# A change to a kernel

A Trainium2 kernel in raw Bass. Each change is traced through the code before it is run; then its result is given, and at the end why.

## The inputs

From the reference program:

~~~python
D_MODEL = 2048
BATCH = 1
SEQ = 256
DEPTH = 2
D_MIX = D_MODEL
HEAD_DIM = 128
N_HEADS_A = 8
N_HEADS_B = 8
D_A = N_HEADS_A * HEAD_DIM
D_B = N_HEADS_B * HEAD_DIM
IDX_HEADS = 16
IDX_DIM = 64
TOPK_MAX = 256
Q_BLOCK = 128
RET_CHUNK = 128
N_BUCKETS = 32
MAX_EXACT = 16
MAX_DISTANCE = 128
ROPE_BASE = 10000.0
EPS = 1e-6
IN_SIZES = (D_A, HEAD_DIM, HEAD_DIM, D_A, IDX_HEADS * IDX_DIM, IDX_DIM, IDX_HEADS, D_B, D_B, D_B, D_B)
N_IN = 2 * D_A + 2 * HEAD_DIM + IDX_HEADS * IDX_DIM + IDX_DIM + IDX_HEADS + 4 * D_B
DEPTH_2 = 1
CHUNK = 64
N_META = 16
SB_HEADS = 8
FOX_HEADS = 8
SB_WIDTH = SB_HEADS * HEAD_DIM
FOX_WIDTH = FOX_HEADS * HEAD_DIM
MIX_WIDTH = SB_WIDTH + FOX_WIDTH
C_IN = 3 * SB_WIDTH + 4 * FOX_WIDTH + FOX_HEADS
PEER_HEADS = 8
PEER_TOPK = 16
N_KEYS = 128
N_EXPERTS = N_KEYS * N_KEYS
D_KEY = 256
PEER_BLOCK = 128
_drawn_inputs = setup_inputs
def setup_inputs(seed=0):
    out = dict(first_inputs(seed))
    for name, value in second_inputs(seed + 1).items():
        if name != "x":
            out[name + "_2"] = value
    return out
def setup_inputs(seed=0):
    import zlib
    import numpy as np
    out = dict(_drawn_inputs(seed))
    spreads = {}
    factors = {'q_norm_gain': 6.737,
     'k_norm_gain': 6.798,
     'ret_norm_gain': 2.79,
     'fox_q_gain_2': 4.65,
     'fox_k_gain_2': 4.994,
     'sb_out_gain_2': 8.072,
     'fox_out_gain_2': 13.626,
     'norm_ffn_2': 7.933}
    for name, (base, spread) in spreads.items():
        noise = np.random.default_rng([zlib.crc32(name.encode()), seed]).standard_normal(out[name].shape)
        drawn = base * np.exp(spread * noise) if base else spread * noise
        out[name] = __import__('jax').numpy.asarray(drawn.astype(out[name].dtype))
    for name, factor in factors.items():
        out[name] = (out[name] * factor).astype(out[name].dtype)
    return out
~~~

## The kernel

This version passes the check below. Parts that the changes do not touch are left out, as marked.

~~~python
from contextlib import ExitStack
import numpy as np
import concourse.bass as bass
from concourse import mybir
ALU = mybir.AluOpType
ACT = mybir.ActivationFunctionType
F32 = mybir.dt.float32
FR = mybir.dt.float32r
I32 = mybir.dt.int32
U32 = mybir.dt.uint32
AX = mybir.AxisListType.X
D = 2048
NK = 16
EPS = 1e-6
NEGV = -1.0e30
TAKEN = -3.0e38
SC = 128.0 ** -0.5
QA, KA, VA, GA, QI, KI, WI, QB, KB, VB, GB = (0, 1024, 1152, 1280, 2304, 3328, 3392, 3408, 4432, 5456, 6480)
GBP, FHP = (QI, 6144)
NP = 6488
SQ, SK, SV, FQ, FK, FV, FG, FL = (0, 1024, 2048, 3072, 4096, 5120, 6144, 7168)
MSK, MSV, MFK, MFV, MFL = (0, 1024, 2048, 3072, 4096)
ID, ONE, TRL, TRU, NTT, SM, NSM, INV, CUT, SEL, ROW, NCW = (0, 128, 256, 384, 512, 640, 768, 896, 976, 980, 996, 1000)
# ... lines 24 to 26 left out
def constants():
# ... lines 28 to 40 left out
    cw[:, CUT] = np.tile(np.array(cut, np.float32), 4)
# ... lines 42 to 51 left out
class Lane:
    def __init__(self, sem):
        self.sem, self.n, self.q, self.seen = sem, 0, [], {}
    def now(self):
        return (self.sem, self.n)
    def wait(self, *marks):
        for m in marks:
            if m is None or m[1] == 0 or self.seen.get(id(m[0]), 0) >= m[1]:
                continue
            self.seen[id(m[0])] = m[1]
            self.q.append(lambda e, m=m: e.wait_ge(m[0], m[1]))
    def do(self, fn, *marks):
        self.wait(*marks)
        self.n += 1
        self.q.append(lambda e, fn=fn: fn(e).then_inc(self.sem, 1))
        return self.now()
    def then(self, fn, *marks):
        return self.do(fn, *marks, self.now())
    def plain(self, fn, *marks):
        self.wait(*marks)
        self.q.append(fn)
    def dma(self, sem, cnt, fn, *marks):
        self.wait(*marks)
        cnt[0] += 16
        self.q.append(lambda e, fn=fn: fn(e).then_inc(sem, 16))
        return (sem, cnt[0])
def mixer_peer_program(nc, I, out):
    with ExitStack() as ctx:
        def sb(name, shape, dt=F32):
            return ctx.enter_context(nc.sbuf_tensor(name, shape, dt))
        def sem(name):
            return ctx.enter_context(nc.semaphore(name))
        V, A, T, G, S_ = (Lane(sem("l_" + n)) for n in ("v", "a", "t", "g", "s"))
        NS, NB = 4, 3
# ... lines 86 to 89 left out
        P = sb("P", [128, 2, NP])
# ... lines 91 to 93 left out
        U = sb("U", [128, 4104])
        TAB = sb("TAB", [128, 4224])
        S = sb("S", [128, 2560])
        SY = sb("SY", [128, 2560])
        CW = sb("CW", [128, NCW])
# ... lines 99 to 105 left out
        MI = sb("MI", [128, 1408])
        KIT = MI[:, 0:512].rearrange("p (a n) -> p a n", a=2)
        KAT, IW, NEG = MI[:, 512:768], MI[:, 768:1024], MI[:, 1024:1408]
        sm = sb("sm", [128, 88])
        smy = sb("smy", [128, 72])
        lf = sb("lf", [128, 3, 8])
        fcol = sb("fcol", [128, 2, 8])
        ident = CW[:, ID:ID + 128]
        ones = CW[:, ONE:ONE + 128]
        pp = [ctx.enter_context(nc.psum_tensor(f"pp{i}", [128, 512], F32)) for i in range(4)]
        side_bank, side_free = pp[3], [None]
        tp = [ctx.enter_context(nc.psum_tensor(f"tp{i}", [128, 1024], F32)) for i in range(2)]
        pp_free = [None] * 3
        tp_free = [[], []]
        tpn = [0]
        def pair():
            i = tpn[0] % 2
            tpn[0] += 1
            T.wait(*tp_free[i])
            return tp[i], i
        r_sem = [sem(f"s_r{i}") for i in range(NS)]
# ... lines 127 to 129 left out
        s_c, s_cn = sem("s_c"), [0]
        s_d, s_dn = sem("s_d"), [0]
        s_m, s_mn = [sem(f"s_m{j}") for j in range(3)], [[0], [0], [0]]
        s_o, s_on = sem("s_o"), [0]
        def load(src, shape):
            i = rn[0] % NS
            rn[0] += 1
            a, b = shape
            v = ring[:, i, 0:a * b].rearrange("p (a b) -> p a b", a=a)
            m = S_.dma(r_sem[i], r_cnt[i], lambda e: e.dma_start(v, src), *r_free[i])
            return v, m, i
        def mm(o, l, r, start, stop, *marks, skip=False, last=False):
            f = lambda e: e.matmul(o, l, r, start=start, stop=stop, skip_group_check=skip)
            if last:
                return T.do(f, *marks)
            T.plain(f, *marks)
        def tr(o, i, *marks, last=False, k=128):
            f = lambda e: e.transpose(o, i, ident[0:k, 0:k])
            if last:
                return T.do(f, *marks)
            T.plain(f, *marks)
        todo, other, side = [], [], []
        def step(q):
            while q:
                try:
                    next(q[0])
                    return
                except StopIteration:
                    q.pop(0)
        owed = [0.0, 0.0, 0.0]
        def pump(rates):
            for k, q in ((0, todo), (1, other), (2, side)):
                owed[k] += rates[k]
                while owed[k] >= 1:
                    step(q)
                    owed[k] -= 1
        def drain(q):
            while q:
                step(q)
        def act(o, i, f, *marks, **kw):
            return A.then(lambda e: e.activation(o, i, f, **kw), *marks)
        def tt(o, a, b, op, *marks):
            return V.then(lambda e: e.tensor_tensor(o, a, b, op), *marks)
        def ts(o, a, s1, s2, op0, op1, *marks):
            if s2 is None:
                return V.then(lambda e: e.tensor_scalar(o, a, s1, None, op0), *marks)
            return V.then(lambda e: e.tensor_scalar(o, a, s1, s2, op0, op1), *marks)
        def stt(o, a, s, b, op0, op1, *marks):
            return V.then(lambda e: e.scalar_tensor_tensor(out=o, in0=a, scalar=s, in1=b, op0=op0, op1=op1), *marks)
        def red(o, i, op, *marks):
            return V.then(lambda e: e.tensor_reduce(o, i, AX, op), *marks)
        def vcopy(o, i, *marks):
            return V.then(lambda e: e.tensor_copy(o, i), *marks)
        def recip(o, i, *marks):
            return V.then(lambda e: e.reciprocal(o, i), *marks)
        def rstd(o, ss, n, t1, t2, *marks):
            ts(t1, ss, 1.0 / n, EPS, ALU.mult, ALU.add, *marks)
            ts(o.bitcast(I32), t1.bitcast(I32), -0.5, 1597463007.0, ALU.mult, ALU.add)
            for _ in range(4):
                tt(t2, o, o, ALU.mult)
                stt(t2, t2, -0.5, t1, ALU.mult, ALU.mult)
                m = stt(o, t2, 1.5, o, ALU.add, ALU.mult)
            return m
        x_d = I["x"].rearrange("a (t p) d -> (a p) t d", p=128)
        A.dma(s_c, s_cn, lambda e: e.dma_start(CW[:, :], I["cw"]))
        stk = S[:, 0:128]
        stk2 = S[:, 128:256]
        r0 = 0
        for nm, nr in ROWS1:
            ap = I[nm]
            src = (ap if len(ap.shape) == 2 else ap.rearrange("(a n) -> a n", a=1)).rearrange("a (k p) -> (a k) p", p=128)
            A.dma(s_c, s_cn, lambda e, r=r0, n=nr, s=src: e.dma_start(stk[r:r + n, :], s))
            r0 += nr
        A.dma(s_c, s_cn, lambda e: e.dma_start(stk2[0:96, :], I["b_mod"].rearrange("a (k p) -> (a k) p", p=128)))
        posr = S[:, 1256:1512].bitcast(I32)
        posc = S[:, 1512:1514].bitcast(I32)
        poss = S[:, 1516:1580].bitcast(I32)
        rb, rb0 = S[:, 1584:1616], S[:, 1616:1648]
        A.dma(s_c, s_cn, lambda e: e.dma_start(posr, I["positions"][0, :].partition_broadcast(128)))
        for t in range(2):
            A.dma(s_c, s_cn, lambda e, t=t: e.dma_start(
                posc[:, t:t + 1], I["positions"][0, t * 128:(t + 1) * 128].rearrange("(p a) -> p a", a=1)))
        mz = V.then(lambda e: e.memset(S[:, 1584:1648], 0.0))
        for q in range(4):
            A.dma(s_c, s_cn, lambda e, q=q: e.dma_start(
                poss[32 * q:32 * q + 32, :], I["positions"][0, 64 * q:64 * q + 64].partition_broadcast(32)))
            A.dma(s_c, s_cn, lambda e, q=q: e.dma_start(
                rb[32 * q:32 * q + 32, 8 * q:8 * q + 8], I["rel_bias"]), mz)
            A.dma(s_c, s_cn, lambda e, q=q: e.dma_start(
                rb0[32 * q + 1:32 * q + 32, 8 * q:8 * q + 8], I["rel_bias"][0:31, :]))
        c_in = A.dma(s_c, s_cn, lambda e: e.dma_start(x[:, :, :], x_d))
        pr, i = pair()
        tr(pr[:, 0:102], stk[0:102, :], c_in, k=102)
        m = tr(pr[:, 512:608], stk2[0:96, :], last=True, k=96)
        vcopy(cols[:, :], pr[:, 0:102], m)
        c_col = vcopy(bcol[:, :], pr[:, 512:608])
        tp_free[i] = [c_col]
        off, o = {}, 0
        for nm, nr in ROWS1:
            off[nm] = o
            o += nr
        def col(nm, k=0, n=1):
            return cols[:, off[nm] + k:off[nm] + k + n]
# ... lines 233 to 237 left out
        def tables():
            pf = S[:, 1648:1650]
            pk = S[:, 1652:1908]
            ang = S[:, 1908:2036]
            kf = S[:, 2036:2164]
            ki = S[:, 2164:2292].bitcast(I32)
            vcopy(pf, posc, c_in)
            vcopy(pk, posr)
            TP = 6.283185307179586
            C1 = 6.28125
            C2 = float(np.float32(TP - C1))
            C2 = float(np.float32(np.round(C2 * 2 ** 21) / 2 ** 21))
            C3 = float(TP - C1 - C2)
            a2 = ang.rearrange("p (t n) -> p t n", t=2)
            for t in range(2):
                ts(a2[:, t, :], CW[:, INV:INV + 64], pf[:, t:t + 1], None, ALU.mult, None)
            for w in (1, 0):
                ts(kf, ang, 1.0 / TP, 0.25 * (1 - w), ALU.mult, ALU.add)
                vcopy(ki, kf)
                vcopy(kf, ki)
                r = cs[:, w, :, :].rearrange("p t n -> p (t n)")
                stt(r, kf, -C1, ang, ALU.mult, ALU.add)
                stt(r, kf, -C2, r, ALU.mult, ALU.add)
                stt(r, kf, -C3, r, ALU.mult, ALU.add)
                if w == 0:
                    ts(r, r, 0.5 * np.pi, None, ALU.add, None)
                m = ts(r, r, 3.1415925, -3.1415925, ALU.min, ALU.max)
                cs_done[0] = act(r, r, ACT.Sin, m)
            psf = S[:, 2292:2356]
            vcopy(psf, poss)
            tt(rb, rb, rb0, ALU.subtract)
            yield
            for t in range(2):
                hit = TAB[:, 0:4096]
                for half in range(2):
                    hv = hit.rearrange("p (i q) -> p i q", q=128)
                    tt(hv, pk[:, t * 128:(t + 1) * 128].unsqueeze(1).to_broadcast([128, 32, 128]),
                       psf[:, half * 32:(half + 1) * 32].unsqueeze(2).to_broadcast([128, 32, 128]), ALU.subtract,
                       T.now())
                    mh = ts(hit, hit, CW[:, CUT:CUT + 1], None, ALU.is_ge, None)
                    yield
                    pr, i = pair()
                    for k in range(32):
                        m = mm(pr[:, k * 32:(k + 1) * 32], hv[:, k, :], rb, True, True, mh, last=(k == 31))
                    pv = pr[:, :].rearrange("p (i q h) -> p q h i", q=4, h=8)
                    for q in range(2 if t == 0 else 4):
                        o, n = (0, 128) if t == 0 else (1024, 256)
                        uv = U[:, o:o + 8 * n].rearrange("p (h n) -> p h n", h=8)
                        k0 = 64 * q + 32 * half
                        r = act(uv[:, :, k0:k0 + 32], pv[:, q, :, :], ACT.Copy, m)
                    tp_free[i] = [r]
                    RX.pe = RY.pe = m
                    yield
        mod_ready = {}
        def mod_done(l, g0, g1):
            mc = mcol[:, l, 4 * g0:4 * g1]
            tt(mc, mrow[:, 4 * g0:4 * g1], bcol[:, l * 48 + 4 * g0:l * 48 + 4 * g1], ALU.add)
            if g1 == 8:
                sc_ = mcol[:, l, 16:32]
                ts(sc_, sc_, 1.0, None, ALU.add, None)
                tt(sc_, sc_, col("norm_gain", 16 * l, 16), ALU.mult)
            mod_ready[l, g1] = V.now()
# ... lines 300 to 319 left out
        def mods(l, g0, g1):
            for g in range(g0, g1):
                yield from mod_group(l, g)
            mod_done(l, g0, g1)
        class Room:
            def __init__(self, s, small, half):
                self.S, self.H = s, half
                self.ss = small[:, 0:24]
                self.q1, self.q2, self.q3 = (small[:, 24 + 8 * j:32 + 8 * j] for j in range(3))
                self.mx, self.rs, self.m8 = small[:, 48:56], small[:, 56:64], small[:, 64:72]
                self.pe = self.act = self.vec = self.done = None
        RX = Room(S, sm, TAB[:, 0:2112])
        RY = Room(SY, smy, TAB[:, 2112:4224])
        ss, q1, q2, q3 = RX.ss, RX.q1, RX.q2, RX.q3
        def row_norm(meta, squared=True):
            A.wait(V.now(), T.now())
            if not squared:
                for t in range(2):
                    act(P[:, t, 0:D], x[:, t, :], ACT.Square, accum_out=ss[:, t:t + 1])
            else:
                for t in range(2):
                    red(ss[:, t:t + 1], ss[:, 8 + 4 * t:12 + 4 * t], ALU.add, A.now())
            if meta:
                act(P[0:16, 1, D:2 * D], P[0:16, 0, D:2 * D], ACT.Square, s_meta, accum_out=ss[0:16, 2:3])
                rstd(q1[0:16, 2:3], ss[0:16, 2:3], D, q2[0:16, 2:3], q3[0:16, 2:3], A.now())
            m = rstd(q1[:, 0:2], ss[:, 0:2], D, q2[:, 0:2], q3[:, 0:2], A.now())
            m2 = [ts(P[:, 1, 0:D], x[:, 1, :], q1[:, 1:2], None, ALU.mult, None, T.now()),
                  act(P[:, 0, 0:D], x[:, 0, :], ACT.Copy, m, scale=q1[:, 0:1])]
            if meta:
                m2.append(act(P[0:16, 1, D:2 * D], P[0:16, 0, D:2 * D], ACT.Copy, scale=q1[0:16, 2:3]))
            return m2
        def to_h(src, ready, ev):
            for k0 in range(0, NK, 4):
                R = (RX, RY)[k0 // 4 % 2]
# ... lines 354 to 371 left out
        def split(wd, c0, w, pc):
            raw, m, i = load(wd[pc * 256:(pc + 1) * 256, c0:c0 + w].rearrange("(k p) n -> p k n", p=128), (2, w))
            j = w_n[0] % NB
            w_n[0] += 1
            hi, lo = (b[j][:, 0:2 * w].rearrange("p (k n) -> p k n", k=2) for b in (wH, wL))
            mh = A.do(lambda e: e.activation(hi, raw, ACT.Copy), m, w_free[j])
            ml = V.do(lambda e: e.tensor_tensor(lo, raw, hi.bitcast(F32), ALU.subtract), mh, w_free[j])
            r_free[i] = [ml]
            return raw, hi, lo, m, ml, i, j
        def three(o, l, r, first, final, *marks, skip=False, last=False):
            mm(o, l[0], r[0], first, False, *marks, skip=skip)
            mm(o, l[0], r[1], False, False, skip=skip)
            return mm(o, l[1], r[0], False, final, skip=skip, last=last)
        ahead, asked = [], [0]
        def begin(wd, groups):
            asked[0] = 0
            for pc in range(NB - 1):
                ahead.append(split(wd, *groups[0], pc))
                asked[0] += 1
        def feed(h, parts, pc):
            if not parts:
                parts.append(next(h))
            if pc % 2 == 0 and pc < 6 and len(parts) < pc // 2 + 2:
                parts.append(next(h))
            return parts[pc // 2]
        def project(wd, groups, h, store, after=None, meta=None, rates=lambda n: (1, 1, 1)):
# ... lines 398 to 428 left out
        def meta_sum(dst, n, fin):
            side_free[0] = mc = act(msum[:, 0:n], side_bank[:, 0:n], ACT.Copy, fin, msum_pe[0])
            yield
            pr, i = pair()
            m = msum_pe[0] = mm(pr[0:16, 0:n], CW[:, SEL:SEL + 16], msum[:, 0:n], True, True, mc, last=True)
            tp_free[i] = [act(dst, pr[0:16, 0:n], ACT.Copy, m)]
            evac[0] = A.now()
        evac = [None]
        def head_rms(R, v, nh, p, *marks):
            m = act(R.S[0:p, 0:nh * 128], v, ACT.Square, R.pe, V.now(), *marks)
            red(R.ss[0:p, 0:nh], R.S[0:p, 0:nh * 128].rearrange("p (h d) -> p h d", h=nh), ALU.add, m)
            R.act = m
            yield
            m = rstd(R.q1[0:p, 0:nh], R.ss[0:p, 0:nh], 128, R.q2[0:p, 0:nh], R.q3[0:p, 0:nh])
            for h in range(nh):
                hv = v[:, h * 128:(h + 1) * 128]
                R.done = A.do(lambda e, h=h, hv=hv: e.activation(hv, hv, ACT.Copy, scale=R.q1[0:p, h:h + 1]), m)
            yield
        def gate(R, g0, y0):
            for t in range(2):
                y = P[:, t, y0:y0 + 1024]
                tt(y, y, P[:, t, g0:g0 + 1024], ALU.mult, R.done)
                yield
        def store_gate(p0, w, t, ps, m, silu, over=None, at=None):
            g = P[:, t, p0:p0 + w] if p0 is not None else at
            m = act(g, ps, ACT.Exp, m, over, scale=-1.0)
            ts(g, g, 1.0, None, ALU.add, None, m)
            m = recip(g, g)
            return tt(g, g, ps, ALU.mult) if silu else m
        def turn_heads(R, src, dst, nh, ready, **kw):
            for h0 in range(0, nh, 4):
                n = min(4, nh - h0)
                pr, i = pair()
                for h in range(n):
                    for t in range(2):
                        o = h * 256 + t * 128
                        m = tr(pr[:, o:o + 128], src(t, h0 + h), ready, last=(h == n - 1 and t == 1))
                r = act(dst[:, h0:h0 + n, :], pr[:, 0:n * 256].rearrange("p (h n) -> p h n", h=n), ACT.Copy,
                        m, R.pe, **kw)
                tp_free[i] = [r]
                yield r
        def sparse(l, ready):
            R, S, mx, rs, m8 = RX, RX.S, RX.mx, RX.rs, RX.m8
            TA = R.H[:, 0:2048].rearrange("p (h n) -> p h n", h=8)
# ... lines 473 to 589 left out
        def retention(half, ready):
            R, S = RY, RY.S
# ... lines 592 to 606 left out
            TQ = R.H[:, 0:1024].rearrange("p (h n) -> p h n", h=4)
            TK = R.H[:, 1024:2048].rearrange("p (h n) -> p h n", h=4)
# ... lines 609 to 652 left out
        def cgroups(*spans):
            r = []
            for c0, n, w in spans:
                r += [(c0 + j * w, w) for j in range(n)]
            return r
        def square(n, t, m):
            act(SY[:, t * 512:t * 512 + 512], x[:, t, n * 512:(n + 1) * 512], ACT.Square, m, RY.pe,
                accum_out=ss[:, 8 + 4 * t + n:9 + 4 * t + n])
            RY.act = A.now()
        def store_p(n, c0, w, t, ps, m):
            if GA <= c0 < QI:
                return store_gate(c0, w, t, ps, m, True)
            if c0 >= GB:
                return store_gate(GBP + c0 - GB, w, t, ps, m, True, qi_read[0])
            return act(P[:, t, c0:c0 + w], ps, ACT.Copy, m)
        early = row_norm(False, squared=False)
        todo.append(tables())
        for k, _ in enumerate(mods(0, 0, 8)):
            if k % 7 == 3:
                step(todo)
        drain(todo)
        side += [mods(0, 8, 12), mods(1, 0, 8), mods(1, 8, 12)]
        for l in range(2):
# ... lines 676 to 716 left out
            gr = off["ret_norm_gain"] + 8 * l
            def ev(k, o, ps, *mk):
                if k < 8:
                    return act(o, ps, ACT.Copy, *mk)
                return act(o, ps, ACT.Copy, *mk, scale=cols[:, gr + k - 8:gr + k - 7])
# ... lines 722 to 725 left out
            def store_x(n, c0, w, t, ps, m):
                tmp = S[:, 1024 + t * 512:1024 + (t + 1) * 512]
                r = tt(tmp, ps, gb[:, c0:c0 + w], ALU.mult, m)
                square(n, t, tt(x[:, t, c0:c0 + w], x[:, t, c0:c0 + w], tmp, ALU.add))
                return r
            project(I["w_out"][l], cgroups((0, 4, 512)), h, store_x)
            drain(side)
        PM = U[0:16, 0:4104]
# ... lines 734 to 738 left out
        pr, i = pair()
# ... lines 740 to 742 left out
        tp_free[i] = [tt(hM[:, :, 16:32], pr[:, 0:256].rearrange("p (k n) -> p k n", k=16),
                         col("norm_mix_2", 0, 16).unsqueeze(2).to_broadcast([128, 16, 16]), ALU.mult, m)]
        bf = sm[:, 72:80]
        m_bf = G.dma(s_m[1], s_mn[1], lambda e: e.dma_start(bf, I["b_forget_2"].rearrange("a h -> (a h)").partition_broadcast(128)))
        A.wait(T.now(), V.now())
        def meta(c0, w):
            for a, b in ((SK, MSK), (SV, MSV), (FK, MFK), (FV, MFV)):
                if a <= c0 < a + 1024:
                    return 0, PM[:, b + c0 - a:b + c0 - a + w]
            if c0 + w > FL:
                return FL - c0, PM[:, MFL:MFL + 8]
            return None
        def turn_keys(R, src, msrc, TB, ready, **kw):
            for mk in turn_heads(R, src, TB[:, :, 16:272], 4, ready, **kw):
                yield mk
            pr, i = pair()
            for h in range(4):
                m = tr(pr[:, h * 16:(h + 1) * 16], msrc(h), k=16, last=(h == 3))
            mk = act(TB[:, :, 0:16], pr[:, 0:64].rearrange("p (h n) -> p h n", h=4), ACT.Copy, m, **kw)
            tp_free[i] = [mk]
            yield mk
        def stick(half, ready):
            R, S = RY, RY.S
            TA = R.H[:, 0:1024].rearrange("p (h n) -> p h n", h=4)
            TB = R.H[:, 1024:2112].rearrange("p (h n) -> p h n", h=4)
            z = S[:, 0:1280].rearrange("p (h n) -> p h n", h=2)
            L = S[:, 1280:2560].rearrange("p (h n) -> p h n", h=2)
# ... lines 770 to 847 left out
        def out_rms(R, c0):
            for t in range(2):
                v = P[:, t, c0:c0 + 1024]
                tt(R.S[:, 0:1024], v, v, ALU.mult, R.pe, R.act, R.done)
                yield
                red(R.ss[:, 0:1], R.S[:, 0:1024], ALU.add)
                rstd(R.q1[:, 0:1], R.ss[:, 0:1], 1024, R.q2[:, 0:1], R.q3[:, 0:1])
                ts(v, v, R.q1[:, 0:1], None, ALU.mult, None)
                yield
        mf_done = [None]
        def fox(half, ready):
            R, S, mx, rs, q1 = RX, RX.S, RX.mx, RX.rs, RX.q1
            TA = R.H[:, 0:1024].rearrange("p (h n) -> p h n", h=4)
            TB = R.H[:, 1024:2112].rearrange("p (h n) -> p h n", h=4)
            tru = CW[:, TRU:TRU + 128]
            if half == 0:
                for t in range(3):
                    p = 16 if t == 2 else 128
# ... lines 866 to 890 left out
            for g in (2 * half, 2 * half + 1):
                if g % 2 == 0:
                    h0 = 2 * g
                    for _ in turn_heads(R, lambda t, h: P[:, t, FQ + (h0 + h) * 128:FQ + (h0 + h + 1) * 128], TA, 4, mr,
                                        scale=gq):
                        yield
                    for mk in turn_keys(R, lambda t, h: P[:, t, FK + (h0 + h) * 128:FK + (h0 + h + 1) * 128],
                                        lambda h: PM[:, MFK + (h0 + h) * 128:MFK + (h0 + h + 1) * 128], TB, mr, scale=gk):
                        yield
                lb = S[:, 1792:2560].rearrange("p (h t n) -> p h t n", h=2, t=3)
                for h in range(2):
                    for t in range(3):
                        p = 16 if t == 2 else 128
                        mb = A.do(lambda e, h=h, t=t, p=p, g=g, lb=lb: e.activation(
                            lb[0:p, h, t, :], ones[0:p, :], ACT.Copy, scale=lf[0:p, t, 2 * g + h:2 * g + h + 1]),
                            R.pe, mf_done[0])
                for t in range(2):
                    nk = 144 + 128 * t
                    pr, i = pair()
                    for h in range(2):
                        o = h * 512
                        mm(pr[:, o:o + nk], TA[:, 2 * (g % 2) + h, t * 128:(t + 1) * 128], TB[:, 2 * (g % 2) + h, 0:nk], True, False,
                           mk, mb)
                        mm(pr[:, o:o + 16], lb[0:16, h, 2, :], tru[0:16, 0:16], False, False)
                        for c in range(16, nk, 128):
                            mm(pr[:, o + c:o + c + 128], lb[0:16, h, 2, :], ones[0:16, :], False, False)
                        m = mm(pr[:, o + 16:o + 144], lb[:, h, 0, :], tru, False, t == 0, last=True)
                        if t == 1:
                            mm(pr[:, o + 144:o + 272], lb[:, h, 0, :], ones, False, False)
                            m = mm(pr[:, o + 144:o + 272], lb[:, h, 1, :], tru, False, True, last=True)
                    R.pe = m
                    s = S[:, 0:2 * nk].rearrange("p (h n) -> p h n", h=2)
                    tp_free[i] = [act(s, pr.rearrange("p (h n) -> p h n", h=2)[:, :, 0:nk], ACT.Copy, m, V.now(),
                                      scale=SC)]
                    dg = s[:, :, nk - 128:nk]
                    tt(dg, dg, CW[:, NTT:NTT + 128].unsqueeze(1).to_broadcast([128, 2, 128]), ALU.add, A.now())
                    red(mx[:, 0:2], s, ALU.max)
                    fc = fcol[:, t, 2 * g:2 * g + 2]
                    tt(mx[:, 0:2], mx[:, 0:2], fc, ALU.add)
                    m = tt(mx[:, 0:2], fc, mx[:, 0:2], ALU.subtract)
                    for h in range(2):
                        me = A.do(lambda e, h=h, s=s: e.activation(
                            s[:, h, :], s[:, h, :], ACT.Exp, bias=mx[:, h:h + 1], accum_out=rs[:, h:h + 1]), m)
                    R.act = me
                    yield
                    pr, i = pair()
                    nt = t + 2
                    for h in range(2):
                        tr(pr[0:16, h * 512:h * 512 + 128], s[:, h, 0:16], me)
                        for kt in range(1, nt):
                            m = tr(pr[:, h * 512 + kt * 128:h * 512 + (kt + 1) * 128],
                                   s[:, h, 16 + (kt - 1) * 128:16 + kt * 128], last=True)
                    R.pe = m
                    pT = S[:, 1024:1792].rearrange("p (h n) -> p h n", h=2)
                    prh = pr.rearrange("p (h n) -> p h n", h=2)
                    act(pT[0:16, :, 0:128], prh[0:16, :, 0:128], ACT.Copy, m)
                    mp = act(pT[:, :, 128:nt * 128], prh[:, :, 128:nt * 128], ACT.Copy)
                    tp_free[i] = [mp]
                    mrs = recip(rs[:, 0:2], rs[:, 0:2], me)
                    yield
                    pr, i = pair()
                    for h in range(2):
                        o = h * 128
                        hv = (2 * g + h) * 128
                        mm(pr[:, o:o + 128], pT[0:16, h, 0:128], PM[:, MFV + hv:MFV + hv + 128], True, False, mp)
                        for kt in range(1, nt):
                            m = mm(pr[:, o:o + 128], pT[:, h, kt * 128:(kt + 1) * 128],
                                   P[:, kt - 1, FV + hv:FV + hv + 128], False, kt == nt - 1, last=True)
                    R.pe = m
                    for h in range(2):
                        o = FQ + (2 * g + h) * 128
                        R.done = A.do(lambda e, h=h, o=o, t=t, pr=pr: e.activation(
                            P[:, t, o:o + 128], pr[:, h * 128:(h + 1) * 128], ACT.Copy, scale=rs[:, h:h + 1]), m, mrs)
                    tp_free[i] = [R.done]
                    yield
            if half:
                yield from out_rms(R, FQ)
        def gate_fox():
            for t in range(2):
                for y0, g in ((FQ, MI[:, t * 688:(t + 1) * 688]), (FQ + 688, P[:, t, FHP:FHP + 336])):
                    y = P[:, t, y0:y0 + g.shape[1]]
                    tt(y, y, g, ALU.mult)
                yield
# ... lines 974 to 977 left out
        def store_2(n, c0, w, t, ps, m):
            if c0 == FG + 688:
                r = store_gate(FHP, 336, t, ps[:, 0:336], m, False)
                return act(P[:, t, FHP + 336:FHP + 344], ps[:, 336:344], ACT.Copy, r)
            if c0 >= FG:
                return store_gate(None, w, t, ps, m, False, at=MI[:, t * 688 + c0 - FG:t * 688 + c0 - FG + w])
            return act(P[:, t, c0:c0 + w], ps, ACT.Copy, m)
        def after(n):
            drain(side)
            if n in (3, 9):
                other.append(stick(n // 9, A.now()))
            if n in (6, 12):
                todo.append(fox(n // 12, A.now()))
            if n == 14:
                todo.append(gate_fox())
        T.wait(V.now())
        project(I["w_in_2"][0], groups, h, store_2, after, meta, rates=lambda n: (0.8 if n < 13 else 1, 0.6, 1))
        while todo or other:
# ... lines 996 to 1002 left out
        def store_h(n, c0, w, t, ps, m):
            m = tt(x[:, t, c0:c0 + w], x[:, t, c0:c0 + w], ps, ALU.add, m)
            square(n, t, m)
            return m
# ... lines 1007 to 1066 left out
        ca = U[:, 2048:4096]
        V.wait(T.now(), A.now())
        def scores(t):
            for b0 in (0, 8):
                pr, i = pair()
                for b in range(8):
                    m = mm(pr[:, b * 128:(b + 1) * 128], qT[:, b0 + b, t * 128:(t + 1) * 128],
                           skT[:, (b0 + b) * 128:(b0 + b + 1) * 128], True, True, msk, A.now(), last=(b == 7))
                tp_free[i] = [act(sc[:, b0 * 128:(b0 + 8) * 128], pr[:, :], ACT.Copy, m, V.now())]
        def top16(src, val, idx):
            V.then(lambda e: e.max(val[:, 0:8], src), A.now())
            V.then(lambda e: e.max_index(idx[:, 0:8], val[:, 0:8], src))
            V.then(lambda e: e.match_replace(src, val[:, 0:8], src, TAKEN))
            V.then(lambda e: e.max(val[:, 8:16], src))
            V.then(lambda e: e.max_index(idx[:, 8:16], val[:, 8:16], src))
# ... lines 1082 to 1128 left out
        def gather(tab, t, j, mi):
            i = g_order.pop(0)
            g_order.append(i)
            return gs[i], G.dma(g_sem[i], g_cnt[i], lambda e: e.indirect_dma_start(
                gs[i], None, tab[0], bass.IndirectOffsetOnAxis(ap=ix[:, t, j:j + 1], axis=0)), mi, g_free[i]), i
        def dots(t, j0, between):
            for j in range(j0, j0 + 32):
                u, m, i = gather(I["peer_u_2"], t, j, mi[t, j0 // 16])
                g_free[i] = V.then(lambda e, u=u, j=j: e.tensor_tensor_reduce(
                    out=u, in0=u, in1=hn[t], scale=1.0, scalar=0.0, op0=ALU.mult, op1=ALU.add,
                    accum_out=aa[:, t, j:j + 1]), m)
                if between:
                    pump((0.6, 0, 0))
        def mix(t):
            for j in range(128):
                v, m, i = gather(I["peer_v_2"], t, j, None)
                g_free[i] = V.then(lambda e, v=v, j=j: e.scalar_tensor_tensor(
                    out=x[:, t, :], in0=v, scalar=co[:, t, j:j + 1], in1=x[:, t, :], op0=ALU.mult, op1=ALU.add), m)
        mi = {}
        G.wait(T.now(), V.now(), A.now())
        scores(0)
        todo.append(choose(0, 0))
# ... lines 1151 to 1166 left out
        for t in range(2):
            mix(t)
            m = S_.dma(s_o, s_on, lambda e, t=t: e.dma_start(o_d[:, t, :], x[:, t, :]), V.now())
        S_.wait(m)
        block = ctx.enter_context(nc.Block())
        for lane, deco in ((S_, block.sync), (A, block.scalar), (V, block.vector), (G, block.gpsimd), (T, block.tensor)):
            def run(e, lane=lane):
                for f in lane.q:
                    f(e)
            deco(run)
_INS = ["x", "c", "positions", "rel_bias", "norm_gain", "w_mod", "b_mod", "w_in", "q_norm_gain", "k_norm_gain",
# ... lines 1178 to 1180 left out
def kernel(**inputs):
# ... lines 1182 to 1189 left out
    for name, a in given.items():
        arrays[f"in_{name}"] = a
        args[name] = nc.dram_tensor(f"in_{name}", a.shape, _mybir.dt.from_np(a.dtype), kind="ExternalInput").ap()
    o = nc.dram_tensor("out_0", (1, 256, 2048), F32, kind="ExternalOutput").ap()
# ... lines 1194 to 1197 left out
~~~

## The check

Each version is built for the chip and then run in the instruction-level simulator with its race detector on. The run must end, and the outputs must be finite and agree with the reference within bounds. A version can fail by a data race, a semaphore race, a deadlock, NaN or inf, wrong values, a read of memory that it has not written, or a refusal by the build. The simulator fills memory that was never written with NaN and refuses most reads of bytes that still belong to an earlier tile. The race detector takes semaphore waits and drains, with what follows from them, as order. Queue order serves between TensorE's matmuls and transposes, except in the row-tile case below; on another engine it does not order a compute instruction's write after an earlier compute instruction's read, whatever the distance. It also counts as data races, when nothing orders them, two engines on one PSUM bank and 32-partition quadrant, reads included; two matmuls from different row tiles of one tiling mode into one bank and quadrant; and two Pool instructions in which different Q7 cores both read or both write the same 16 partitions, the cores being counted from each operand's start partition. A wait on an engine's compute instruction covers its earlier compute instructions. Most reads of SBUF or PSUM bytes last written under another tensor's name are refused, padding included.

## Change 1, to the kernel above

~~~diff
--- before.py
+++ after.py
@@ -6,6 +6,7 @@
 ACT = mybir.ActivationFunctionType
 F32 = mybir.dt.float32
 FR = mybir.dt.float32r
+BF = mybir.dt.bfloat16
 I32 = mybir.dt.int32
 U32 = mybir.dt.uint32
 AX = mybir.AxisListType.X
@@ -185,7 +186,7 @@
         def rstd(o, ss, n, t1, t2, *marks):
             ts(t1, ss, 1.0 / n, EPS, ALU.mult, ALU.add, *marks)
             ts(o.bitcast(I32), t1.bitcast(I32), -0.5, 1597463007.0, ALU.mult, ALU.add)
-            for _ in range(4):
+            for _ in range(3):
                 tt(t2, o, o, ALU.mult)
                 stt(t2, t2, -0.5, t1, ALU.mult, ALU.mult)
                 m = stt(o, t2, 1.5, o, ALU.add, ALU.mult)
@@ -200,24 +201,25 @@
             src = (ap if len(ap.shape) == 2 else ap.rearrange("(a n) -> a n", a=1)).rearrange("a (k p) -> (a k) p", p=128)
             A.dma(s_c, s_cn, lambda e, r=r0, n=nr, s=src: e.dma_start(stk[r:r + n, :], s))
             r0 += nr
-        A.dma(s_c, s_cn, lambda e: e.dma_start(stk2[0:96, :], I["b_mod"].rearrange("a (k p) -> (a k) p", p=128)))
+        c_in = A.dma(s_c, s_cn, lambda e: e.dma_start(stk2[0:96, :], I["b_mod"].rearrange("a (k p) -> (a k) p", p=128)))
         posr = S[:, 1256:1512].bitcast(I32)
         posc = S[:, 1512:1514].bitcast(I32)
         poss = S[:, 1516:1580].bitcast(I32)
         rb, rb0 = S[:, 1584:1616], S[:, 1616:1648]
-        A.dma(s_c, s_cn, lambda e: e.dma_start(posr, I["positions"][0, :].partition_broadcast(128)))
+        G.dma(s_d, s_dn, lambda e: e.dma_start(posr, I["positions"][0, :].partition_broadcast(128)))
         for t in range(2):
-            A.dma(s_c, s_cn, lambda e, t=t: e.dma_start(
+            G.dma(s_d, s_dn, lambda e, t=t: e.dma_start(
                 posc[:, t:t + 1], I["positions"][0, t * 128:(t + 1) * 128].rearrange("(p a) -> p a", a=1)))
         mz = V.then(lambda e: e.memset(S[:, 1584:1648], 0.0))
         for q in range(4):
-            A.dma(s_c, s_cn, lambda e, q=q: e.dma_start(
+            G.dma(s_d, s_dn, lambda e, q=q: e.dma_start(
                 poss[32 * q:32 * q + 32, :], I["positions"][0, 64 * q:64 * q + 64].partition_broadcast(32)))
-            A.dma(s_c, s_cn, lambda e, q=q: e.dma_start(
+            G.dma(s_d, s_dn, lambda e, q=q: e.dma_start(
                 rb[32 * q:32 * q + 32, 8 * q:8 * q + 8], I["rel_bias"]), mz)
-            A.dma(s_c, s_cn, lambda e, q=q: e.dma_start(
+            G.dma(s_d, s_dn, lambda e, q=q: e.dma_start(
                 rb0[32 * q + 1:32 * q + 32, 8 * q:8 * q + 8], I["rel_bias"][0:31, :]))
-        c_in = A.dma(s_c, s_cn, lambda e: e.dma_start(x[:, :, :], x_d))
+        p_in = s_d, s_dn[0]
+        x_in = G.dma(s_m[0], s_mn[0], lambda e: e.dma_start(x[:, :, :], x_d))
         pr, i = pair()
         tr(pr[:, 0:102], stk[0:102, :], c_in, k=102)
         m = tr(pr[:, 512:608], stk2[0:96, :], last=True, k=96)
@@ -241,7 +243,7 @@
             ang = S[:, 1908:2036]
             kf = S[:, 2036:2164]
             ki = S[:, 2164:2292].bitcast(I32)
-            vcopy(pf, posc, c_in)
+            vcopy(pf, posc, p_in)
             vcopy(pk, posr)
             TP = 6.283185307179586
             C1 = 6.28125
@@ -266,28 +268,38 @@
             psf = S[:, 2292:2356]
             vcopy(psf, poss)
             tt(rb, rb, rb0, ALU.subtract)
+            rp = P[:, 0, 4096:4160].bitcast(BF)
+            for k in range(3):
+                vcopy(rp[:, k * 32:(k + 1) * 32], rb)
+                if k < 2:
+                    tt(rb, rb, rp[:, k * 32:(k + 1) * 32], ALU.subtract)
             yield
+            hit_read = [None, None]
             for t in range(2):
-                hit = TAB[:, 0:4096]
                 for half in range(2):
-                    hv = hit.rearrange("p (i q) -> p i q", q=128)
-                    tt(hv, pk[:, t * 128:(t + 1) * 128].unsqueeze(1).to_broadcast([128, 32, 128]),
-                       psf[:, half * 32:(half + 1) * 32].unsqueeze(2).to_broadcast([128, 32, 128]), ALU.subtract,
-                       T.now())
-                    mh = ts(hit, hit, CW[:, CUT:CUT + 1], None, ALU.is_ge, None)
+                    hv = P[:, half, 2048:4096].bitcast(BF).rearrange("p (i q) -> p i q", q=128)
+                    mh = stt(hv, pk[:, t * 128:(t + 1) * 128].unsqueeze(1).to_broadcast([128, 32, 128]),
+                             CW[:, CUT:CUT + 1],
+                             psf[:, half * 32:(half + 1) * 32].unsqueeze(2).to_broadcast([128, 32, 128]),
+                             ALU.subtract, ALU.is_ge, hit_read[half])
                     yield
-                    pr, i = pair()
-                    for k in range(32):
-                        m = mm(pr[:, k * 32:(k + 1) * 32], hv[:, k, :], rb, True, True, mh, last=(k == 31))
-                    pv = pr[:, :].rearrange("p (i q h) -> p q h i", q=4, h=8)
-                    for q in range(2 if t == 0 else 4):
-                        o, n = (0, 128) if t == 0 else (1024, 256)
-                        uv = U[:, o:o + 8 * n].rearrange("p (h n) -> p h n", h=8)
-                        k0 = 64 * q + 32 * half
-                        r = act(uv[:, :, k0:k0 + 32], pv[:, q, :, :], ACT.Copy, m)
-                    tp_free[i] = [r]
-                    RX.pe = RY.pe = m
-                    yield
+                    for part in range(2):
+                        pr = pp[part]
+                        for k in range(16 * part, 16 * part + 16):
+                            o = (k % 16) * 32
+                            for b in range(3):
+                                m = mm(pr[:, o:o + 32], hv[:, k, :], rp[:, b * 32:(b + 1) * 32], b == 0, b == 2,
+                                       mh, pp_free[part], last=(k % 8 == 7 and b == 2))
+                            if k % 16 == 7:
+                                yield
+                        pv = pr[:, :].rearrange("p (i q h) -> p q h i", q=4, h=8)
+                        for q in range(2 if t == 0 else 4):
+                            o, n = (0, 128) if t == 0 else (1024, 256)
+                            uv = U[:, o:o + 8 * n].rearrange("p (h n) -> p h n", h=8)
+                            k0 = 64 * q + 32 * half + 16 * part
+                            pp_free[part] = act(uv[:, :, k0:k0 + 16], pv[:, q, :, :], ACT.Copy, m)
+                        hit_read[half] = RX.pe = RY.pe = m
+                        yield
         mod_ready = {}
         def mod_done(l, g0, g1):
             mc = mcol[:, l, 4 * g0:4 * g1]
@@ -665,10 +677,12 @@
             if c0 >= GB:
                 return store_gate(GBP + c0 - GB, w, t, ps, m, True, qi_read[0])
             return act(P[:, t, c0:c0 + w], ps, ACT.Copy, m)
+        A.wait(x_in)
+        V.wait(x_in)
         early = row_norm(False, squared=False)
         todo.append(tables())
         for k, _ in enumerate(mods(0, 0, 8)):
-            if k % 7 == 3:
+            if k % 3 == 2:
                 step(todo)
         drain(todo)
         side += [mods(0, 8, 12), mods(1, 0, 8), mods(1, 8, 12)]
@@ -855,6 +869,75 @@
                 ts(v, v, R.q1[:, 0:1], None, ALU.mult, None)
                 yield
         mf_done = [None]
+        def fox_pair(R, g, TA, TB, mk):
+            S, mx, rs = R.S, R.mx, R.rs
+            tru = CW[:, TRU:TRU + 128]
+            lb = S[:, 1792:2560].rearrange("p (h t n) -> p h t n", h=2, t=3)
+            for h in range(2):
+                for t in range(3):
+                    p = 16 if t == 2 else 128
+                    mb = A.do(lambda e, h=h, t=t, p=p, g=g, lb=lb: e.activation(
+                        lb[0:p, h, t, :], ones[0:p, :], ACT.Copy, scale=lf[0:p, t, 2 * g + h:2 * g + h + 1]),
+                        R.pe, V.now(), mf_done[0])
+            for t in range(2):
+                nk = 144 + 128 * t
+                pr, i = pair()
+                for h in range(2):
+                    o = h * 512
+                    mm(pr[:, o:o + nk], TA[:, 2 * (g % 2) + h, t * 128:(t + 1) * 128], TB[:, 2 * (g % 2) + h, 0:nk], True, False,
+                       mk, mb)
+                    mm(pr[:, o:o + 16], lb[0:16, h, 2, :], tru[0:16, 0:16], False, False)
+                    for c in range(16, nk, 128):
+                        mm(pr[:, o + c:o + c + 128], lb[0:16, h, 2, :], ones[0:16, :], False, False)
+                    m = mm(pr[:, o + 16:o + 144], lb[:, h, 0, :], tru, False, t == 0, last=True)
+                    if t == 1:
+                        mm(pr[:, o + 144:o + 272], lb[:, h, 0, :], ones, False, False)
+                        m = mm(pr[:, o + 144:o + 272], lb[:, h, 1, :], tru, False, True, last=True)
+                R.pe = m
+                s = S[:, 0:2 * nk].rearrange("p (h n) -> p h n", h=2)
+                tp_free[i] = [act(s, pr.rearrange("p (h n) -> p h n", h=2)[:, :, 0:nk], ACT.Copy, m, V.now(),
+                                  scale=SC)]
+                dg = s[:, :, nk - 128:nk]
+                tt(dg, dg, CW[:, NTT:NTT + 128].unsqueeze(1).to_broadcast([128, 2, 128]), ALU.add, A.now())
+                red(mx[:, 0:2], s, ALU.max)
+                fc = fcol[:, t, 2 * g:2 * g + 2]
+                tt(mx[:, 0:2], mx[:, 0:2], fc, ALU.add)
+                m = tt(mx[:, 0:2], fc, mx[:, 0:2], ALU.subtract)
+                for h in range(2):
+                    me = A.do(lambda e, h=h, s=s: e.activation(
+                        s[:, h, :], s[:, h, :], ACT.Exp, bias=mx[:, h:h + 1], accum_out=rs[:, h:h + 1]), m)
+                R.act = me
+                yield
+                pr, i = pair()
+                nt = t + 2
+                for h in range(2):
+                    tr(pr[0:16, h * 512:h * 512 + 128], s[:, h, 0:16], me)
+                    for kt in range(1, nt):
+                        m = tr(pr[:, h * 512 + kt * 128:h * 512 + (kt + 1) * 128],
+                               s[:, h, 16 + (kt - 1) * 128:16 + kt * 128], last=True)
+                R.pe = m
+                pT = S[:, 1024:1792].rearrange("p (h n) -> p h n", h=2)
+                prh = pr.rearrange("p (h n) -> p h n", h=2)
+                act(pT[0:16, :, 0:128], prh[0:16, :, 0:128], ACT.Copy, m)
+                mp = act(pT[:, :, 128:nt * 128], prh[:, :, 128:nt * 128], ACT.Copy)
+                tp_free[i] = [mp]
+                mrs = recip(rs[:, 0:2], rs[:, 0:2], me)
+                yield
+                pr, i = pair()
+                for h in range(2):
+                    o = h * 128
+                    hv = (2 * g + h) * 128
+                    mm(pr[:, o:o + 128], pT[0:16, h, 0:128], PM[:, MFV + hv:MFV + hv + 128], True, False, mp)
+                    for kt in range(1, nt):
+                        m = mm(pr[:, o:o + 128], pT[:, h, kt * 128:(kt + 1) * 128],
+                               P[:, kt - 1, FV + hv:FV + hv + 128], False, kt == nt - 1, last=True)
+                R.pe = m
+                for h in range(2):
+                    o = FQ + (2 * g + h) * 128
+                    R.done = A.do(lambda e, h=h, o=o, t=t, pr=pr: e.activation(
+                        P[:, t, o:o + 128], pr[:, h * 128:(h + 1) * 128], ACT.Copy, scale=rs[:, h:h + 1]), m, mrs)
+                tp_free[i] = [R.done]
+                yield
         def fox(half, ready):
             R, S, mx, rs, q1 = RX, RX.S, RX.mx, RX.rs, RX.q1
             TA = R.H[:, 0:1024].rearrange("p (h n) -> p h n", h=4)
@@ -897,72 +980,15 @@
                     for mk in turn_keys(R, lambda t, h: P[:, t, FK + (h0 + h) * 128:FK + (h0 + h + 1) * 128],
                                         lambda h: PM[:, MFK + (h0 + h) * 128:MFK + (h0 + h + 1) * 128], TB, mr, scale=gk):
                         yield
-                lb = S[:, 1792:2560].rearrange("p (h t n) -> p h t n", h=2, t=3)
-                for h in range(2):
-                    for t in range(3):
-                        p = 16 if t == 2 else 128
-                        mb = A.do(lambda e, h=h, t=t, p=p, g=g, lb=lb: e.activation(
-                            lb[0:p, h, t, :], ones[0:p, :], ACT.Copy, scale=lf[0:p, t, 2 * g + h:2 * g + h + 1]),
-                            R.pe, mf_done[0])
-                for t in range(2):
-                    nk = 144 + 128 * t
-                    pr, i = pair()
-                    for h in range(2):
-                        o = h * 512
-                        mm(pr[:, o:o + nk], TA[:, 2 * (g % 2) + h, t * 128:(t + 1) * 128], TB[:, 2 * (g % 2) + h, 0:nk], True, False,
-                           mk, mb)
-                        mm(pr[:, o:o + 16], lb[0:16, h, 2, :], tru[0:16, 0:16], False, False)
-                        for c in range(16, nk, 128):
-                            mm(pr[:, o + c:o + c + 128], lb[0:16, h, 2, :], ones[0:16, :], False, False)
-                        m = mm(pr[:, o + 16:o + 144], lb[:, h, 0, :], tru, False, t == 0, last=True)
-                        if t == 1:
-                            mm(pr[:, o + 144:o + 272], lb[:, h, 0, :], ones, False, False)
-                            m = mm(pr[:, o + 144:o + 272], lb[:, h, 1, :], tru, False, True, last=True)
-                    R.pe = m
-                    s = S[:, 0:2 * nk].rearrange("p (h n) -> p h n", h=2)
-                    tp_free[i] = [act(s, pr.rearrange("p (h n) -> p h n", h=2)[:, :, 0:nk], ACT.Copy, m, V.now(),
-                                      scale=SC)]
-                    dg = s[:, :, nk - 128:nk]
-                    tt(dg, dg, CW[:, NTT:NTT + 128].unsqueeze(1).to_broadcast([128, 2, 128]), ALU.add, A.now())
-                    red(mx[:, 0:2], s, ALU.max)
-                    fc = fcol[:, t, 2 * g:2 * g + 2]
-                    tt(mx[:, 0:2], mx[:, 0:2], fc, ALU.add)
-                    m = tt(mx[:, 0:2], fc, mx[:, 0:2], ALU.subtract)
-                    for h in range(2):
-                        me = A.do(lambda e, h=h, s=s: e.activation(
-                            s[:, h, :], s[:, h, :], ACT.Exp, bias=mx[:, h:h + 1], accum_out=rs[:, h:h + 1]), m)
-                    R.act = me
-                    yield
-                    pr, i = pair()
-                    nt = t + 2
-                    for h in range(2):
-                        tr(pr[0:16, h * 512:h * 512 + 128], s[:, h, 0:16], me)
-                        for kt in range(1, nt):
-                            m = tr(pr[:, h * 512 + kt * 128:h * 512 + (kt + 1) * 128],
-                                   s[:, h, 16 + (kt - 1) * 128:16 + kt * 128], last=True)
-                    R.pe = m
-                    pT = S[:, 1024:1792].rearrange("p (h n) -> p h n", h=2)
-                    prh = pr.rearrange("p (h n) -> p h n", h=2)
-                    act(pT[0:16, :, 0:128], prh[0:16, :, 0:128], ACT.Copy, m)
-                    mp = act(pT[:, :, 128:nt * 128], prh[:, :, 128:nt * 128], ACT.Copy)
-                    tp_free[i] = [mp]
-                    mrs = recip(rs[:, 0:2], rs[:, 0:2], me)
-                    yield
-                    pr, i = pair()
-                    for h in range(2):
-                        o = h * 128
-                        hv = (2 * g + h) * 128
-                        mm(pr[:, o:o + 128], pT[0:16, h, 0:128], PM[:, MFV + hv:MFV + hv + 128], True, False, mp)
-                        for kt in range(1, nt):
-                            m = mm(pr[:, o:o + 128], pT[:, h, kt * 128:(kt + 1) * 128],
-                                   P[:, kt - 1, FV + hv:FV + hv + 128], False, kt == nt - 1, last=True)
-                    R.pe = m
-                    for h in range(2):
-                        o = FQ + (2 * g + h) * 128
-                        R.done = A.do(lambda e, h=h, o=o, t=t, pr=pr: e.activation(
-                            P[:, t, o:o + 128], pr[:, h * 128:(h + 1) * 128], ACT.Copy, scale=rs[:, h:h + 1]), m, mrs)
-                    tp_free[i] = [R.done]
-                    yield
+                if half and g == 2:
+                    other.append(fox_pair(RY, 3, TA, TB, mk))
+                    yield from fox_pair(R, 2, TA, TB, mk)
+                    while other:
+                        step(other)
+                        yield
+                    RX.pe, RX.act, RX.done = T.now(), A.now(), A.now()
+                    break
+                yield from fox_pair(R, g, TA, TB, mk)
             if half:
                 yield from out_rms(R, FQ)
         def gate_fox():
@@ -1138,7 +1164,7 @@
                     out=u, in0=u, in1=hn[t], scale=1.0, scalar=0.0, op0=ALU.mult, op1=ALU.add,
                     accum_out=aa[:, t, j:j + 1]), m)
                 if between:
-                    pump((0.6, 0, 0))
+                    pump((0.34, 0, 0))
         def mix(t):
             for j in range(128):
                 v, m, i = gather(I["peer_v_2"], t, j, None)
~~~

### Trace

1. Hunks in order.
 - `BF` is added.
 - `rstd` drops from 4 Newton rounds to 3.
 - Position, bias and `x` loads move from A to G. Positions and bias now count on `s_d` and are marked `p_in`; `x` counts on `s_m[0]` and is marked `x_in`. `c_in` now ends at the `b_mod` load.
 - `tables` waits `p_in`, splits `rb` into three bf16 parts in `P[:, 0, 4096:4160]`, builds hits in bf16 in `P[:, half, 2048:4096]`, and multiplies into `pp[0]` and `pp[1]` instead of a `tp` pair.
 - A and V wait `x_in` before `row_norm`; table steps go to `k % 3 == 2`.
 - The fox group body becomes `fox_pair`. For half 1, group 3 runs on `RY` through `other`.
 - The pump rate in `dots` becomes 0.34.

2. `rstd`. Is three rounds too few? The bit-trick start is off by about 3.4 %, and each round maps e to about 1.5e². That gives 1.7e-3, then 4.5e-6, then 3e-11, below fp32 resolution. The value is unchanged apart from rounding.

3. `c_in`. Needed by it are `CW` (identity), `stk` and `stk2`. All are on `s_c` before or at the `b_mod` load, and the mark is the total at that point, so every one has landed. T waits it in the first `tr`. V waits T's `m` in `vcopy(cols...)`, so V's later reads of `CW` (INV, CUT) follow from that wait.

4. `p_in`. The `s_d` DMAs up to `p_in` are one `posr`, two `posc`, then 4 × 3: 15 in all, 240 if the count starts at 0. The mark equals that full total, so no partial fill of these 15 alone can meet it. The Trainium skill warns that two in-flight DMAs sharing a semaphore break an intermediate wait; here the wait is on the sum of these 15. The memset of `S[:, 1584:1648]` must precede `rb` and `rb0`: the q=0 `rb` load waits `mz`, and its `rb0` sits behind that wait in G's issue stream. The `posr`, `posc` and `poss` columns (1256–1580) lie below 1584. Row 0 of each `rb0` block keeps the memset zero. Could another user of `s_d` overlap the wait? `mod_group` and `gate_rows` are left out; no printed line shows one.

5. `x_in`. `s_m[0]` gets 16 from this load. `A.wait(x_in)` and `V.wait(x_in)` stand before `early = row_norm(False, squared=False)`, whose first reads are A's Square, then `ts` on V. No printed line touches `x` between the load and these waits. The printed later use of this family is `s_m[1]`, a different semaphore.

6. The bf16 split. `P[:, 0, 4096:4160]` is 64 words, hence 128 bf16 elements; three parts use 96. Each `vcopy` rounds, and `tt(rb, rb, rp...)` forms an exact residual. Three 8-bit mantissas cover fp32's 24 bits. Since hits are 0 or 1, the sum of three products stays at fp32 accuracy. Each V step carries `V.now()` through `then`, which orders the in-place read and write.

7. The hit test. Before: `(pk - psf) >= cut`; after: `(pk - cut) >= psf`. For integer positions and modest cuts both are exact and equal; the cut list itself is left out. Operands are pk broadcast to [128,32,128], a [128,1] fp32 scalar and psf broadcast, with bf16 output in SBUF. Both tensor inputs start at partition 0. Capacity: 2048 words = 4096 bf16 = 32 × 128.

8. WAR on hits. t=0 uses `hit_read[0]` and `[1]`, both None, with no earlier table read of those bytes. At t=1, half 0 waits T's `m` from t=0, half 0, part 1: the last k is 31, where `k % 8 == 7 and b == 2` sets `last`, so `m` is a real mark covering all reads. `row_norm` without `meta` uses columns 0:2048 of `P` only, disjoint from 2048:4160.

9. Matmuls. Part 0, k=0: o=0; three matmuls with start on b=0 and stop on b=2. k=7 increments and yields. k=15: o=480, ending at 512, one full bank. Part 1, k=16: o=0 in `pp[1]`; k=31 closes. Does a start clear a neighbour's sum? The Trainium skill's PSUM page says `first_mm` clears bits over the whole bank but not data. Each three-matmul group ends before the next starts, so nothing pending is lost. Both operands are bf16, the output fp32 PSUM.

10. Can another generator write `pp[0]` during the mid-bank yield? Table steps interleave with `mods`, and `mod_group` is left out. The same `mods` later run in `side` beside `project`, and `side_bank = pp[3]` is kept apart from the three-entry `pp_free`. That points away from a clash without proving it.

11. Evacuation. `p (i q h)` over 512 gives i=16, so the view per q is [128,8,16]. k0 = 64q + 32half + 16part peaks at 192+32+16=240, ending at 256; for t=0 it ends at 128. Four A copies wait `m`, and the last mark goes to `pp_free[part]`, which the next matmuls on that bank wait on. All of U's columns are covered as before. Projection's A copies into `P` come after later T work, which follows the table reads in T order.

12. `fox_pair` for g=0..2 keeps the old body, with `V.now()` added to the `lb` wait. Arguments `g`, `TA`, `TB`, `mk` are bound per call. No pair is held across a yield: each segment takes one and sets `tp_free[i]`.

13. Half 1. At g=2, `turn_heads` fills heads 4..7 into `TA`/`TB` (RX.H), and `mk` is A's last copy. `other.append(fox_pair(RY, 3, ...))` queues behind `stick(1)`, so SY has one owner at a time. Is A's `lb` write into SY[1792:2560] ordered after stick's accesses? It waits `RY.pe` and `V.now()`. Stick's end is left out; if it closes with `out_rms`, V there waits `R.act` and `R.done`, so A's reads follow from the V wait.

14. Inside the RY pair: `rs` is rewritten by Exp at t=1 after A's scale read at t=0, with `act(s...)` between them waiting on all earlier A work. `mx` is rewritten by V after `tt(dg...)` waits `A.now()`. `pT` and `s` rewrites wait a later T mark. `P` writes for heads 6,7 are disjoint from heads 4,5, and all four query heads were transposed beforehand.

15. Join. `while other: step(other)` runs a different generator from fox, so none is re-entered. Then `RX.pe, RX.act, RX.done` take T and A marks, and `out_rms(R, FQ)` waits them before reading all eight heads. The `break` skips only g=3, already done. `gate_fox` follows in `todo`. A later `square` on SY waits a V mark issued after fox_pair's V reads.

16. Pump 0.34: 32 trips give about 10 steps per block. Whether `choose` is drained before its `mi` entry is used lies in left-out lines; a rate alone changes only interleaving.

17. Weighing: no printed line shows a fault. Riskiest is A's `lb` write into SY for group 3, closed by `R.pe, V.now(), mf_done[0]`; next are `pp[0]`/`pp[1]` between table steps, guarded by `pp_free[part]`. The remaining doubt is left-out users of `s_d` and `s_m[0]`, and stick's tail. The forecast is a pass.

Verdict before the run: it passes the check (chance of passing: 75 in 100).

### Result

The version passed the check.

## Why change 1 passed

A near version failed with a data race:

~~~text
PsumBankConflict: PSUM bank conflict (core 0): Activation READ(tp0) and the earlier DVE READ(tp0) both use PSUM bank 4, partitions 0-31, and nothing orders them: the earlier instruction is DVE instruction #50 and engine Activation is only synchronized with DVE instructions through #48.
Prior Instruction I-4619 : DVE TensorCopy wait:S[l_v]>=49 out=[dt.float32@mrow_set+12:[[48, 128], [1, 4]]] in=[dt.float32@tp0_set:[[1024, 128], [1, 4]]]  update:S[l_v]++1
Current Instruction I-1572 : ACT Activation wait:S[l_a]>=12 out=[dt.float32@U_set+32:[[4104, 128], [128, 8], [1, 32]]] in=[dt.float32@tp0_set:[[1024, 128], [1, 8], [32, 32]], 0, 1, 0] func=ActivationFunctionType.Copy  update:S[l_a]++1
~~~

From that version to this one:

~~~diff
--- before.py
+++ after.py
@@ -284,20 +284,21 @@
                              ALU.subtract, ALU.is_ge, hit_read[half])
                     yield
-                    pr, i = pair()
-                    for k in range(32):
-                        for b in range(3):
-                            m = mm(pr[:, k * 32:(k + 1) * 32], hv[:, k, :], rp[:, b * 32:(b + 1) * 32], b == 0, b == 2,
-                                   mh, last=(k % 8 == 7 and b == 2))
-                        if k % 8 == 7 and k < 31:
-                            yield
-                    pv = pr[:, :].rearrange("p (i q h) -> p q h i", q=4, h=8)
-                    for q in range(2 if t == 0 else 4):
-                        o, n = (0, 128) if t == 0 else (1024, 256)
-                        uv = U[:, o:o + 8 * n].rearrange("p (h n) -> p h n", h=8)
-                        k0 = 64 * q + 32 * half
-                        r = act(uv[:, :, k0:k0 + 32], pv[:, q, :, :], ACT.Copy, m)
-                    tp_free[i] = [r]
-                    hit_read[half] = RX.pe = RY.pe = m
-                    yield
+                    for part in range(2):
+                        pr = pp[part]
+                        for k in range(16 * part, 16 * part + 16):
+                            o = (k % 16) * 32
+                            for b in range(3):
+                                m = mm(pr[:, o:o + 32], hv[:, k, :], rp[:, b * 32:(b + 1) * 32], b == 0, b == 2,
+                                       mh, pp_free[part], last=(k % 8 == 7 and b == 2))
+                            if k % 16 == 7:
+                                yield
+                        pv = pr[:, :].rearrange("p (i q h) -> p q h i", q=4, h=8)
+                        for q in range(2 if t == 0 else 4):
+                            o, n = (0, 128) if t == 0 else (1024, 256)
+                            uv = U[:, o:o + 8 * n].rearrange("p (h n) -> p h n", h=8)
+                            k0 = 64 * q + 32 * half + 16 * part
+                            pp_free[part] = act(uv[:, :, k0:k0 + 16], pv[:, q, :, :], ACT.Copy, m)
+                        hit_read[half] = RX.pe = RY.pe = m
+                        yield
         mod_ready = {}
         def mod_done(l, g0, g1):
~~~

The place most easily broken is the PSUM bank that a table step holds across a `yield`. While `tables` is suspended in the middle of a bank, `mods` runs, and the message's copy from `tp0` into `mrow` shows that it uses the `tp` tiles, which `pair()` hands out.

The near version took `pr, i = pair()`, yielded inside the k loop, and set `tp_free[i] = [r]` only after the last copy. `pair()` waits on whatever `tp_free[i]` holds when it is called. With only two `tp` tiles, a `mods` step that ran during those yields could take the same tile while its entry was still the old one. The message fits: the DVE TensorCopy from `tp0` into `mrow` (likely from `mod_group`, left out) and the Activation copy from `tp0` into `U` read one bank, and Activation was synchronized with DVE only through #48, while the read was #50.

The passing version uses `pr = pp[part]`, outside the `pair()` rotation. Its matmuls wait `pp_free[part]`, and its copies wait `m`. The rule, two engines on one bank and 32-partition quadrant with reads included, comes from the check; the PSUM page says trn2 raises `PSUM_COLLISION` for it. The old kernel called `pair()` and set `tp_free[i]` with no yield between.

The trace in hindsight. The forecast was right. Steps 9 to 11 carry it: separate banks, `last` marks and `pp_free[part]`. Step 12 states the rule the near version broke, "No pair is held across a yield", but only for `fox_pair`.

One loose step. Step 9: "clears bits over the whole bank but not data" leaves out that the page limits it to the quadrants written; here 128 output partitions make that all four, so its conclusion stands.

One false step. Step 11: "Four A copies wait `m`" holds for t=1 only; at t=0 `range(2 if t == 0 else 4)` gives two. The copies also fill columns 0:3072 of `U`, not all 4104 of them; these are the same columns as before, so its conclusion stands.

Step 10 left the `pp[0]` clash open because `mod_group` is left out; the simulator run settles it. Steps 4, 13 and 16 rested on left-out lines; the run settles those for the simulator. Recounted and sound: 15 DMAs and 240, columns 0:2048 against 2048:4160, o up to 480 (ending at 512), k0 up to 240.

To carry over. When a generator gains a yield between taking a rotating PSUM tile and recording its release, check whether another generator can take the same tile meanwhile; the release mark it waits on is still the old one.
